# A change to a kernel

A Trainium2 kernel in raw Bass. Each change is traced through the code before it is run; then its result is given, and at the end why.

## The inputs

From the reference program:

~~~python
D_MODEL = 1024
BATCH = 1
SEQ = 256
DEPTH = 2
D_MIX = D_MODEL
D_MLSTM = D_MIX // 2
D_SB = D_MIX - D_MLSTM
H_MLSTM = 4
DH_MLSTM = D_MLSTM // H_MLSTM
H_SB = 8
DH_SB = D_SB // H_SB
CONV_K = 4
MLSTM_CHUNK = 64
SB_BLOCK = 128
P_IN = 4 * D_MLSTM + 2 * H_MLSTM + 3 * D_SB
D_FF_DENSE = 2752
N_EXPERTS = 8
TOP_K = 2
D_FF_EXPERT = 3584
N_DENSE_LAYERS = (DEPTH + 1) // 2
N_MOE_LAYERS = DEPTH // 2
EPS = 1e-6
M_INIT = -1e30
kernel_name = 'hybrid_mlstm_stickbreak_moe'
_drawn_inputs = setup_inputs
def setup_inputs(seed: int = 0) -> dict:
    key = jax.random.key(seed)
    ks = jax.random.split(key, 20)
    f32 = jnp.float32
    nrm = lambda k, shape, fan_in: jax.random.normal(k, shape, f32) * (fan_in ** -0.5)
    return {
        'x': jax.random.normal(ks[0], (BATCH, SEQ, D_MODEL), f32),
        'norm_mix_g': 1.0 + 0.02 * jax.random.normal(ks[1], (DEPTH, D_MODEL), f32),
        'w_in': nrm(ks[2], (DEPTH, D_MODEL, P_IN), D_MODEL),
        'b_igate': 0.1 * jax.random.normal(ks[3], (DEPTH, H_MLSTM), f32),
        'b_fgate': 3.0 + 3.0 * jax.random.uniform(ks[4], (DEPTH, H_MLSTM), f32),
        'conv_w': nrm(ks[5], (DEPTH, CONV_K, 2 * D_MLSTM), CONV_K),
        'conv_b': 0.02 * jax.random.normal(ks[6], (DEPTH, 2 * D_MLSTM), f32),
        'g_mlstm': 1.0 + 0.02 * jax.random.normal(ks[7], (DEPTH, D_MLSTM), f32),
        'g_sb': 1.0 + 0.02 * jax.random.normal(ks[8], (DEPTH, D_SB), f32),
        'w_out': nrm(ks[9], (DEPTH, D_MIX, D_MODEL), D_MIX),
        'norm_ffn_g': 1.0 + 0.02 * jax.random.normal(ks[10], (DEPTH, D_MODEL), f32),
        'ffn_w_gate': nrm(ks[11], (N_DENSE_LAYERS, D_MODEL, D_FF_DENSE), D_MODEL),
        'ffn_w_up': nrm(ks[12], (N_DENSE_LAYERS, D_MODEL, D_FF_DENSE), D_MODEL),
        'ffn_w_down': nrm(ks[13], (N_DENSE_LAYERS, D_FF_DENSE, D_MODEL), D_FF_DENSE),
        'w_router': nrm(ks[14], (N_MOE_LAYERS, D_MODEL, N_EXPERTS), D_MODEL),
        'moe_w_gate': nrm(ks[15], (N_MOE_LAYERS, N_EXPERTS, D_MODEL, D_FF_EXPERT), D_MODEL),
        'moe_w_up': nrm(ks[16], (N_MOE_LAYERS, N_EXPERTS, D_MODEL, D_FF_EXPERT), D_MODEL),
        'moe_w_down': nrm(ks[17], (N_MOE_LAYERS, N_EXPERTS, D_FF_EXPERT, D_MODEL), D_FF_EXPERT),
        'norm_final_g': 1.0 + 0.02 * jax.random.normal(ks[18], (D_MODEL,), f32),
    }
def setup_inputs(seed=0):
    import zlib
    import numpy as np
    out = dict(_drawn_inputs(seed))
    spreads = {}
    factors = {'b_igate': 38.205,
     'conv_b': 3.439,
     'g_mlstm': 2.902,
     'norm_final_g': 8.381,
     'g_sb': 3.972,
     'norm_ffn_g': 3.289}
    for name, (base, spread) in spreads.items():
        noise = np.random.default_rng([zlib.crc32(name.encode()), seed]).standard_normal(out[name].shape)
        drawn = base * np.exp(spread * noise) if base else spread * noise
        out[name] = __import__('jax').numpy.asarray(drawn.astype(out[name].dtype))
    for name, factor in factors.items():
        out[name] = (out[name] * factor).astype(out[name].dtype)
    return out
~~~

## The kernel

This version passes the check below. Parts that the changes do not touch are left out, as marked.

~~~python
from contextlib import ExitStack
import concourse.bass as bass
from concourse import mybir
F32 = mybir.dt.float32
F32R = mybir.dt.float32r
BF16 = mybir.dt.bfloat16
I32 = mybir.dt.int32
U32 = mybir.dt.uint32
ALU = mybir.AluOpType
ACT = mybir.ActivationFunctionType
AX = mybir.AxisListType
P = 128
TT = 2
D = 1024
KC = D // P
# ... lines 16 to 45 left out
SLOTS = 96
# ... lines 47 to 63 left out
def trunk(nc, x, w_in, b_igate, b_fgate, conv_w, conv_b, g_mlstm, g_sb, w_out,
# ... lines 65 to 69 left out
    with ExitStack() as ctx:
# ... lines 71 to 80 left out
        xT_hi = sb("xT_hi", [P, KC, TT * P], F32R)
        xT_lo = sb("xT_lo", [P, KC, TT * P], F32R)
        with nc.sbuf_tensor("shift", [P, HM, 384], F32) as shift:
            pass
        hid_hi = sb("hid_hi", [P, 2, 1024], F32R)
        hid_lo = sb("hid_lo", [P, 2, 1024], F32R)
# ... lines 87 to 141 left out
        ps = ctx.enter_context(nc.psum_tensor("ps", [P, 8, 512], F32))
# ... lines 143 to 156 left out
        o_hi, o_lo = hid_hi[:, 0, 512:], hid_lo[:, 0, 512:]
# ... lines 158 to 167 left out
        def turned(s, half, c):
            bank = (0 if (s, half) == (ROUTE_SEAM, 1) else 2) + c // 2
            return ps[:, bank, TT * P * (c % 2):TT * P * (c % 2 + 1)]
        def first_rows(k):
            return ps[:, GATHER_BANK[k // 2], P * (k % 2):P * (k % 2) + SLOTS]
        def slot_columns(v):
            return v.rearrange("p (c t) -> p c t", t=P)[:, :, 0:SLOTS]
# ... lines 175 to 297 left out
        e_hid_hi = sem("e_hid_hi")
# ... lines 299 to 308 left out
        MIX_SEAM, FFN_SEAM, ROUTE_SEAM = (0, 2), 1, 3
# ... lines 310 to 312 left out
        def _(sp):
# ... lines 314 to 423 left out
            for t in range(TT):
                for c in range(2):
# ... lines 426 to 429 left out
                    cs = slice(512 * c, 512 * c + 512)
# ... lines 431 to 433 left out
        def _(pool):
# ... lines 435 to 541 left out
            routing_op(pool.tensor_tensor(rt[:, 15, :, 0:2], rt[:, 15, :, 0:2], rt[:, 15, :, 2:4],
                                          ALU.subtract))
# ... lines 544 to 577 left out
            table_op(pool.tensor_tensor(before, upto, before, ALU.subtract))
# ... lines 579 to 606 left out
        def _(act):
# ... lines 608 to 614 left out
            def split(i):
# ... lines 616 to 618 left out
                act.activation(whi[:, i % NSPLIT, :], raw[:, i % NRAW, :], ACT.Copy
# ... lines 620 to 626 left out
            def square(u, m):
# ... lines 628 to 637 left out
                cs = slice(512 * c, 512 * c + 512)
# ... lines 639 to 648 left out
            def hT_copy(s, half, to, upto=KC):
                act.wait_ge(hT_ps, 4 * (s - 1) + 2 * half + TT)
                for c in range(min(4, upto - 4 * half)):
# ... lines 652 to 654 left out
                    act.activation(to[:, k, :], turned(s, half, c), ACT.Copy,
                                   scale=gT[:, s, k:k + 1]).then_inc(hT_hi_ready, 1)
            def rb_copy(s):
                act.wait_ge(rb_ps, s // 2 + 1)
                act.activation(rb[:], ps[:, 5, 0:256], ACT.Copy).then_inc(rb_ready, 1)
            def xT_copy_half(q, half, bank):
                for t in range(TT):
                    act.wait_ge(xT_ps, 2 * q + t + 1)
                    act.activation(xT_hi[:, 4 * half:4 * half + 4, t * P:(t + 1) * P],
                                   ps[:, bank + t, :].rearrange("p (c t) -> p c t", t=P), ACT.Copy
                                   ).then_inc(xT_hi_ready, 1)
            def seam(s):
                square(s, 0)
                square(s, 1)
                hT_copy(s, 0, xT_hi)
# ... lines 670 to 673 left out
                hT_copy(s, 1, xT_hi)
            def mixer(l):
                n, q, s = MIX_BASE[l], 2 * l, MIX_SEAM[l]
                if l == 0:
                    def xT_high(k0, k1):
                        for k in range(k0, k1):
                            act.activation(xT_hi[:, k, :], xT_f[:, k, :], ACT.Copy,
                                           scale=gT[:, s, k:k + 1]).then_inc(hT_hi_ready, 1)
                    def high_part(i, c0, c1, ready):
                        act.activation(whi[:, i, c0:c1], raw[:, i, c0:c1], ACT.Copy).then_inc(ready, 1)
# ... lines 684 to 711 left out
                    act.activation(wif_hi, wif[:], ACT.Copy).then_inc(wif_hi_ready, 1)
# ... lines 713 to 722 left out
                def evacuate(b):
                    act.wait_ge(piece_used, n + 2 * b + 2)
                    bank = ps[:, 2 * (b % 2):2 * (b % 2) + 2, :]
# ... lines 726 to 730 left out
                    for t in range(TT):
                        if b == VM:
                            ins = act.activation(vm[:, t, :, 0:DHM],
                                                 bank[:, t, :].rearrange("p (h d) -> p h d", h=HM),
                                                 ACT.Copy, scale=rstd[:, t:t + 1])
                        else:
                            ins = act.activation((om if b == OM else vs)[:, t, :], bank[:, t, :],
                                                 ACT.Copy, scale=rstd[:, t:t + 1])
# ... lines 739 to 747 left out
                def gate_columns():
                    act.wait_ge(gcol_ps, l + 1)
                    v = ps[:, 6, 64:80].rearrange("p (m t h) -> p m t h", m=2, t=TT)
                    act.activation(acol[:], v[:, 0], ACT.Copy).then_inc(gcol, 1)
                    act.activation(emcol[:], v[:, 1], ACT.Exp, scale=-1.0).then_inc(gcol, 1)
                def decays(hd):
# ... lines 754 to 756 left out
                    for j, s in ((0, slice(0, 256)), (1, slice(256, 384))):
                        act.activation(decay[:, hd, s], shift[:, hd, s], ACT.Exp,
                                       bias=acol[:, j, hd:hd + 1]).then_inc(decay_ready, 1)
                def numerators(hd):
                    act.wait_ge(num_ps, 4 * l + hd + 1)
                    v = ps[:, HEAD_BANK[hd], 0:260].rearrange("p (t d) -> p t d", t=TT)
                    act.activation(y[:, :, hd * P:(hd + 1) * P], v[:, :, 0:P], ACT.Copy
                                   ).then_inc(num_out, 1)
                    act.activation(den[:, :, hd:hd + 1], v[:, :, P:P + 1], ACT.Copy
# ... lines 766 to 770 left out
                def soft(p):
# ... lines 772 to 779 left out
                    if p < 3:
                        act.wait_ge(softp_ready, 4 * l + p + 1)
                        act.activation(soft_hi, softp[:], ACT.Copy).then_inc(soft_hi_ready, 1)
# ... lines 783 to 786 left out
                def pair_rows(p):
                    act.wait_ge(av_ps, 4 * l + p + 1)
                    c = 512 + p * P
                    act.activation(y[:, :, c:c + P], ps[:, 7, 0:256].rearrange(
                        "p (t d) -> p t d", t=TT), ACT.Copy).then_inc(av_out, 1)
# ... lines 792 to 847 left out
            tables("silu_and_others")
            def gate_silu(f, last_piece, width=512):
                act.wait_ge(piece_used, last_piece)
                if f == 0:
                    act.wait_ge(rstd_ready, FFN_SEAM + 1)
                else:
                    act.wait_ge(prod_ready, loop.at("half", TT * f))
                for t in range(TT):
                    act.activation(silu[:, 512 * t:512 * t + width], ps[:, t, 0:width], ACT.Silu,
                                   scale=rstd[:, t:t + 1]).then_inc(sil_ready, 1)
            def hid_high_dense(f, width=512):
                for t in range(TT):
                    act.wait_ge(dense_hidT, loop.at("half", TT * f + t + 1))
                    act.activation(hid_hi[:, f % 2, 512 * t:512 * t + width], ps[:, 2 + t, 0:width],
                                   ACT.Copy).then_inc(hid_hi_ready, 1)
            n = FFN_BASE
            for i in range(4):
                split_upto(n + i + 3)
                if i == 1:
                    gate_silu(0, n + 2)
            for f in range(1, DENSE_FULL):
                for i in range(6):
                    split_upto(n + 4 + 6 * (f - 1) + i + 3)
                    if i == 0:
                        hid_high_dense(f - 1)
                    if i == 1:
                        gate_silu(f, n + gate_piece(f, 1) + 1)
            n += 6 * DENSE_FULL - 2
            hid_high_dense(DENSE_FULL - 1)
            for i in range(4):
                split_upto(n + i + 3)
                if i == 1:
                    gate_silu(DENSE_FULL, n + 2, TAIL)
                    tables("sqrt_and_others")
                if i == 2:
                    hid_high_dense(DENSE_FULL, 2 * P)
            mixer(1)
            s = ROUTE_SEAM
            square(s, 0)
            square(s, 1)
            hT_copy(s, 0, xT_f)
            square(s, 2)
            root(s, 0)
            hT_copy(s, 1, xT_f, ROUTE_ACT)
            square(s, 3)
            root(s, 1)
            split_upto(MOE_BASE + 2)
            tables("exp_and_others")
            act.wait_ge(rexp_in, 1)
            act.activation(rt[:, 10, :, 0:1], rt[:, 9, :, 0:1], ACT.Exp).then_inc(rexp, 1)
            tables("silu_and_others")
            n = MOE_BASE
            def gathered(o):
                for half in range(2):
                    act.wait_ge(xg_ps, loop.at("half", 2 * o + half + 1))
                    act.activation(xT_hi[:, 4 * half:4 * half + 4, 0:SLOTS], slot_columns(ps[:, 2 + half, :]),
                                   ACT.Copy).then_inc(xg_hi_ready, 1)
            def scatter_matrix():
                act.wait_ge(scatT_ps, loop.at("job", 2 - E))
                act.activation(scatT[0:SLOTS], ps[0:SLOTS, 6, 0:256].rearrange("p (t c) -> p t c", t=TT),
                               ACT.Copy).then_inc(scatT_ready, 1)
            def e_silu(i, f):
                act.wait_ge(piece_used, loop.at("piece", n + i + 1))
                act.activation(silu[0:SLOTS, 0:512], ps[0:SLOTS, 2 * (f % 2), :], ACT.Silu
                               ).then_inc(e_sil, 1)
            def hid_high(f):
                act.wait_ge(e_hidT, loop.at("block", f + 1))
                if f >= 2:
                    act.wait_ge(piece_used, loop.at("piece", n + down_piece(f - 2, 1, EB) + 1))
                act.activation(slot_columns(hid_hi[:, f % 2, 0:512]), slot_columns(ps[:, 4 + f % 2, :]),
                               ACT.Copy).then_inc(e_hid_hi, 1)
            def rest_of_job(then_next):
                for i in range(4, JOB_PIECES + (4 if then_next else 0)):
                    if i == JOB_PIECES - 4:
                        hid_high(EB - 1)
                    if then_next or i + NSPLIT < JOB_PIECES:
                        split(n + i + NSPLIT)
                    if i == JOB_PIECES - 4 and not then_next:
                        tables("sqrt_and_others")
                    for f in range(1, EB):
                        if i == gate_piece(f, 1):
                            hid_high(f - 1)
                            act.wait_ge(e_prod, loop.at("block", f))
                            e_silu(i, f)
                    if i == JOB_PIECES - 3 and then_next:
                        gathered(1)
                    if i == JOB_PIECES - 1 and then_next:
                        for c in range(2):
                            if c == 0:
                                act.wait_ge(o_sum, loop.at("job", 1))
                            else:
                                act.wait_ge(piece_used, loop.at("piece", n + JOB_PIECES))
                            act.activation(o_rows[0:SLOTS, c, :], ps[0:SLOTS, 6 + c, :], ACT.Copy
                                           ).then_inc((o_copied, o_free)[c], 1)
                        act.wait_ge(o_copied, loop.at("job", 1))
                        act.wait_ge(o_free, loop.at("job", 2))
                        act.dma_start(o_by_slot[bass.ds(loop.reg * SLOTS, SLOTS), :]
                                      .rearrange("p (b c) -> p b c", b=2), o_rows[0:SLOTS]
                                      ).then_inc(o_stored, 16)
                    if i == JOB_PIECES + 3:
                        e_silu(i, 0)
                        act.wait_ge(o_stored, loop.at("stored", 16))
            def rows_of_job_behind():
                for c in range(2):
                    if c == 0:
                        act.wait_ge(o_sum, loop.at("job", 0))
                    else:
                        act.wait_ge(piece_used, loop.at("piece", n))
                    act.activation((o_hi, o_plain)[c][0:SLOTS], ps[0:SLOTS, 6 + c, :], ACT.Copy
                                   ).then_inc(o_hi_ready, 1)
            def start_of_job(first=False):
                if first:
                    for k in range(KC):
                        if k % 2 == 0:
                            act.wait_ge((xg_first, xg_ps)[k // 2 % 2], k // 4 + 1)
                        act.activation(xT_hi[:, k, 0:SLOTS], first_rows(k), ACT.Copy,
                                       scale=gT[:, ROUTE_SEAM, k:k + 1]).then_inc(xg_first_hi, 1)
                else:
                    gathered(0)
                    scatter_matrix()
                for i in range(4):
                    split(n + i + NSPLIT)
                e_silu(3, 0)
            start_of_job(first=True)
            with act.Fori(0, E - 1) as j:
                loop.reg, loop.per = j, PER_JOB
                rest_of_job(then_next=True)
            loop.reg = E - 1
            scatter_matrix()
            rest_of_job(then_next=False)
            act.wait_ge(table_ready, 1)
            jobs = act.value_load(table_i[0:1, EXTRA:EXTRA + 1], min_val=E, max_val=JOBS)
            with act.Fori(E, JOBS) as j:
                with act.If(j < jobs):
                    loop.reg = j
                    rows_of_job_behind()
                    tables("silu_and_others")
                    for i in range(NSPLIT):
                        split(n + i)
                    start_of_job()
# ... lines 988 to 998 left out
        def _(dve):
# ... lines 1000 to 1011 left out
            def split(i):
                dve.wait_ge(hi_ready, loop.at("piece", i + 1))
                dve.tensor_tensor(wlo[:, i % NSPLIT, :], raw[:, i % NRAW, :],
                                  whi[:, i % NSPLIT, :].bitcast(F32), ALU.subtract).then_inc(lo_ready, 1)
# ... lines 1016 to 1020 left out
            def norm_rows():
                dve.wait_ge(gain_in[0], gains_in[6])
                for t in range(TT):
# ... lines 1024 to 1026 left out
                    for c in range(2):
                        cs = slice(512 * c, 512 * c + 512)
# ... lines 1029 to 1040 left out
            def hT_rest(s, half):
                for c in range(4):
# ... lines 1043 to 1045 left out
                    dve.scalar_tensor_tensor(xT_lo[:, k, :], turned(s, half, c), gT[:, s, k:k + 1],
                                             xT_hi[:, k, :].bitcast(F32), ALU.mult, ALU.subtract
# ... lines 1048 to 1057 left out
            def xT_rest_half(q, half, bank):
                for t in range(TT):
                    dve.wait_ge(xT_hi_ready, 2 * q + t + 1)
                    v = slice(4 * half, 4 * half + 4), slice(t * P, (t + 1) * P)
                    dve.tensor_tensor(xT_lo[:, v[0], v[1]],
                                      ps[:, bank + t, :].rearrange("p (c t) -> p c t", t=P),
                                      xT_hi[:, v[0], v[1]].bitcast(F32), ALU.subtract
                                      ).then_inc(xT_ready, 1)
            def mixer(l):
# ... lines 1067 to 1071 left out
                if l == 0:
                    def xT_low(k0, k1):
                        for k in range(k0, k1):
                            dve.wait_ge(hT_hi_ready, k + 1)
                            dve.scalar_tensor_tensor(xT_lo[:, k, :], xT_f[:, k, :], gT[:, s, k:k + 1],
                                                     xT_hi[:, k, :].bitcast(F32), ALU.mult,
                                                     ALU.subtract).then_inc(hT_ready, 1)
                    def low_part(i, c0, c1, ready):
                        dve.tensor_tensor(wlo[:, i, c0:c1], raw[:, i, c0:c1],
                                          whi[:, i, c0:c1].bitcast(F32), ALU.subtract
# ... lines 1082 to 1102 left out
                    dve.tensor_tensor(wif_lo, wif[:], wif_hi.bitcast(F32), ALU.subtract
# ... lines 1104 to 1109 left out
                def evacuate(b):
                    dve.wait_ge(piece_used, n + 2 * b + 2)
                    dve.wait_ge(rb_ready, l + 1)
                    bank = ps[:, 2 * (b % 2):2 * (b % 2) + 2, :].rearrange(
                        "p b (c t) -> p (b c) t", t=256)
                    if b == QS:
                        ins = dve.scalar_tensor_tensor(qsT[:], bank, DHS ** -0.5, token_scale(4),
                                                       ALU.mult, ALU.mult)
                    else:
                        g = b - QM
                        to = ksT[:] if b == KS else qkp[:, 4 * g:4 * g + 4, 3:259]
                        ins = dve.tensor_tensor(to, bank, token_scale(4), ALU.mult)
# ... lines 1122 to 1157 left out
                def gate_rows():
                    dve.wait_ge(flog, l + 1)
                    own(dve.scalar_tensor_tensor(rows[5], rows[1], 0.0, rows[4],
                                                 ALU.min, ALU.subtract))
                    own(dve.tensor_tensor_scan(rows[2], ones[0:HM, 0:1].to_broadcast([HM, 256]), rows[5], 0.0,
                                               ALU.mult, ALU.add))
                    own(dve.tensor_tensor(rows[6], rows[0], rows[2], ALU.subtract))
# ... lines 1165 to 1176 left out
                def soft(p):
# ... lines 1178 to 1183 left out
                    if p < 3:
                        dve.wait_ge(soft_hi_ready, 3 * l + p + 1)
                        dve.tensor_tensor(soft_lo, softp[:], soft_hi.bitcast(F32), ALU.subtract
# ... lines 1187 to 1254 left out
                for t in range(TT):
                    for hd in range(HM):
                        s = slice(hd * P, (hd + 1) * P)
# ... lines 1258 to 1281 left out
            def hidden(f):
                dve.wait_ge(piece_used, loop.at("piece", FFN_BASE + gate_piece(f, 1) + 3))
                for t in range(TT):
                    v = slice(512 * t, 512 * t + 512)
# ... lines 1286 to 1288 left out
            def hid_low_dense(f, width=512):
                for t in range(TT):
                    dve.wait_ge(hid_hi_ready, loop.at("half", TT * f + t + 1))
                    v = slice(512 * t, 512 * t + width)
                    dve.tensor_tensor(hid_lo[:, f % 2, v], ps[:, 2 + t, 0:width],
                                      hid_hi[:, f % 2, v].bitcast(F32), ALU.subtract
# ... lines 1295 to 1325 left out
                if i == 1:
                    dve.wait_ge(piece_used, n + 2)
                    tail_hidden()
            hid_low_dense(DENSE_FULL, 2 * P)
            mixer(1)
            s = ROUTE_SEAM
            def split_half(i, part):
                if part == 0:
                    dve.wait_ge(hi_ready, i + 1)
                c = slice(PIECE // 2 * part, PIECE // 2 * (part + 1))
                ins = dve.tensor_tensor(wlo[:, i % NSPLIT, c], raw[:, i % NRAW, c],
                                        whi[:, i % NSPLIT, c].bitcast(F32), ALU.subtract)
                if part == 0:
                    own(ins)
                else:
                    ins.then_inc(lo_ready, 1)
            add_row(MOE_BASE, s, 0)
            add_row(MOE_BASE, s, 1)
            split_half(MOE_BASE + 1, 0)
            add_row(MOE_BASE, s, 2)
            split_half(MOE_BASE + 1, 1)
            done[0] = MOE_BASE + 2
            add_row(MOE_BASE, s, 3)
            dve.wait_ge(hT_ps, 4 * (s - 1) + 2 + TT)
            for k in range(ROUTE_ACT, KC):
                dve.tensor_scalar(xT_f[:, k, :], turned(s, 1, k - 4), gT[:, s, k:k + 1], None, ALU.mult
                                  ).then_inc(hT_ready, 1)
            for t in range(TT):
                dve.wait_ge(route_ps, t + 1)
                own(dve.max(out=rt[:, 1, t], in_=ps[:, 4 + 2 * t, 0:E]))
                own(dve.max_index(out=top_i[:, t], in_max=rt[:, 1, t], in_values=ps[:, 4 + 2 * t, 0:E]))
                own(dve.tensor_scalar(rt[:, 3, t], iota_e[:], top_i[:, t, 0:1], None, ALU.is_equal))
                dve.scalar_tensor_tensor(picks_b[:, t], iota_e[:], top_i[:, t, 1:2], rt[:, 3, t],
                                         ALU.is_equal, ALU.add).then_inc(chosen, 1)
                if t == 0:
                    reciprocals(s)
            def first_slots(t):
                dve.wait_ge(count_ps, t + 1)
                dve.wait_ge(chosen, t + 1)
                own(dve.scalar_tensor_tensor(job_pos[:, t, 0:E], ps[:, (5, 7)[t], 8 * t:8 * t + 8], 1.0,
                                             picks_b[:, t], ALU.add, ALU.mult))
                dve.tensor_scalar(slots[:, t, 0:SLOTS], iota[:, 0:SLOTS], job_pos[:, t, 0:1], rstd[:, t:t + 1],
                                  ALU.is_equal, ALU.mult).then_inc(slots_ready, 1)
            first_slots(0)
            own(dve.tensor_tensor(rt[:, 0, :, 0:1], rt[:, 1, :, 1:2], rt[:, 1, :, 0:1], ALU.subtract))
            dve.tensor_tensor(rt[:, 9, :, 0:1], rt[:, 0, :, 0:1],
                              rstd[:].rearrange("p (t o) -> p t o", o=1), ALU.mult
                              ).then_inc(rexp_in, 1)
            first_slots(1)
            n = MOE_BASE
            def one_hot(o):
                if o == 1:
                    dve.wait_ge(xg_ps, 2)
                elif loop.reg is not None:
                    dve.wait_ge(scatT_ps, loop.at("job", 1 - E))
                for t in range(TT):
                    at = job_pos[:, t, bass.ds(loop.reg, 1)] if loop.reg is not None and o == 0 \
                        else job_pos[:, t, (0, E - 1)[o]:(1, E)[o]]
                    dve.tensor_scalar(slots[:, t, 0:SLOTS], iota[:, 0:SLOTS], at, None, ALU.is_equal
                                      ).then_inc(slots_ready, 1)
            def gathered(o):
                for half in range(2):
                    dve.wait_ge(xg_hi_ready, loop.at("half", 2 * o + half - 1))
                    c = slice(4 * half, 4 * half + 4)
                    dve.tensor_tensor(xT_lo[:, c, 0:SLOTS], slot_columns(ps[:, 2 + half, :]),
                                      xT_hi[:, c, 0:SLOTS].bitcast(F32), ALU.subtract
                                      ).then_inc(xg_ready, 1)
            def hid_low(f):
                dve.wait_ge(e_hid_hi, loop.at("block", f + 1))
                dve.tensor_tensor(slot_columns(hid_lo[:, f % 2, 0:512]), slot_columns(ps[:, 4 + f % 2, :]),
                                  slot_columns(hid_hi[:, f % 2, 0:512].bitcast(F32)), ALU.subtract
                                  ).then_inc(e_hid, 1)
            def e_product(f, o=0):
                dve.wait_ge(e_sil, loop.at("block", f + 1 + EB * o))
                dve.tensor_tensor(prod[0:SLOTS, 0:512], silu[0:SLOTS, 0:512], ps[0:SLOTS, 2 * (f % 2) + 1, :],
                                  ALU.mult).then_inc(e_prod, 1)
            def add_job_behind():
                dve.wait_ge(o_hi_ready, loop.at("half", 1))
                dve.tensor_tensor(o_lo[0:SLOTS], ps[0:SLOTS, 6, :], o_hi[0:SLOTS].bitcast(F32), ALU.subtract
                                  ).then_inc(o_ready, 1)
                dve.wait_ge(job_done, loop.at("job", 0))
                dve.wait_ge(picked_added, 4)
                for c in range(2):
                    for t in range(TT):
                        m = TT * c + t
                        dve.wait_ge(scat_ps, loop.at("part", m + 1))
                        ht = h[:, t, 512 * c:512 * c + 512]
                        w = job_w[:, t, bass.ds(loop.reg - 1, 1)]
                        ins = dve.scalar_tensor_tensor(ht, ps[:, 2 + 2 * t + c, :], w, ht,
                                                       ALU.mult, ALU.add)
                        ins.then_inc(part_done[m] if m < 2 * TT - 1 else job_done, 1)
            def exp_sums():
                dve.wait_ge(rexp, 1)
                own(dve.tensor_scalar(rt[:, 11, :, 0:1], rt[:, 10, :, 0:1], 1.0, None, ALU.add))
                dve.reciprocal(rt[:, 11, :, 0:1], rt[:, 11, :, 0:1]).then_inc(exp_summed, 1)
            def count_extras():
                own(dve.tensor_scalar(ovf[:, 2], ps[:, 7, 16:24], float(SLOTS), None, ALU.is_gt))
                own(dve.scalar_tensor_tensor(ovf[:, 0], ps[:, 7, 16:24], float(2 * SLOTS), ovf[:, 2],
                                             ALU.is_gt, ALU.add))
                dve.tensor_tensor_scan(ovf[:, 1], ones[:, 0:E], ovf[:, 0], 0.0, ALU.mult, ALU.add
                                       ).then_inc(extras_counted, 1)
            def counters():
                dve.memset(ssq[:, 0:1], 0.0).then_inc(job_done, E)
                for m in range(2 * TT - 1):
                    dve.memset(ssq[:, m + 1:m + 2], 0.0).then_inc(part_done[m], E - 1)
                dve.memset(ssq_eps[:], 0.0).then_inc(o_free, 1)
                dve.memset(msc[:, 0, 0:1], 0.0).then_inc(o_hi_ready, 2 * E)
                dve.memset(msc[:, 1, 0:1], 0.0).then_inc(scat_ps, 2 * TT * E)
            def routed_rows(t):
                dve.wait_ge(gain_in[1], gains_in[5])
                dve.scalar_tensor_tensor(y[:, t, :], h[:, t, :], rstd[:, t:t + 1], gains[:, 1, :],
                                         ALU.mult, ALU.mult).then_inc(y_ready, 1)
            def add_picked(k):
                t, c = k // 2, k % 2
                dve.wait_ge(picked_in, 16 * 2 * TT)
                dve.wait_ge(pick_w_ready, 1)
                if c:
                    dve.wait_ge(picked_added, k)
                dve.scalar_tensor_tensor(h[:, t, :], picked[t][c], pick_w[:, t, c:c + 1], h[:, t, :],
                                         ALU.mult, ALU.add).then_inc(picked_added, 1)
            def rest_of_job(then_next, with_picks=False):
                for i in range(4, JOB_PIECES + (4 if then_next else 0)):
                    if i == JOB_PIECES - 4:
                        hid_low(EB - 1)
                    for f in range(1, EB):
                        if i == gate_piece(f, 1) + 2:
                            dve.wait_ge(piece_used, loop.at("piece", n + i + 1))
                            e_product(f)
                    if then_next or i + NSPLIT < JOB_PIECES:
                        split(n + i + NSPLIT)
                    for f in range(1, EB):
                        if i == gate_piece(f, 1):
                            hid_low(f - 1)
                    if i == JOB_PIECES - 3 and then_next:
                        gathered(1)
                    if with_picks and i in (15, 21, 27, 33):
                        add_picked((i - 15) // 6)
                    if i == JOB_PIECES + 3:
                        e_product(0, 1)
            def start_of_job(first=False):
# ... lines 1466 to 1469 left out
                else:
                    for k in range(KC):
                        if k % 2 == 0:
                            dve.wait_ge(xg_first_hi, k + 2)
                        ins = dve.scalar_tensor_tensor(
                            xT_lo[:, k, 0:SLOTS], first_rows(k), gT[:, ROUTE_SEAM, k:k + 1],
                            xT_hi[:, k, 0:SLOTS].bitcast(F32), ALU.mult, ALU.subtract)
# ... lines 1477 to 1486 left out
            dve.tensor_tensor(rt[:, 8], picks_b[:], rt[:, 3], ALU.subtract).then_inc(picked_second, 1)
# ... lines 1488 to 1511 left out
        def _(pe):
            loop = Loop()
            def passes(acc, x_hi, x_lo, w_hi, w_lo, start, stop, weights_move):
                for m, (a, b) in enumerate(((x_hi, w_hi), (x_lo, w_hi), (x_hi, w_lo))):
                    lhs, rhs = (a, b) if weights_move else (b, a)
                    ins = pe.matmul(acc, lhs, rhs, start=start and m == 0, stop=stop and m == 2,
                                    skip_group_check=True)
                return ins
# ... lines 1520 to 1523 left out
            def keep_busy(n, bank):
                for _ in range(n):
                    pe.matmul(ps[:, bank, 0:P], zero_b[:], zero_b[:], start=True, stop=True,
                              skip_group_check=True)
            def transpose_y(tiles, half, t, bank):
                pe.wait_ge(y_ready, tiles + t + 1)
                for c in range(4):
                    c0 = 512 * half + c * P
                    ins = pe.transpose(ps[:, bank + t, c * P:(c + 1) * P], y[:, t, c0:c0 + P],
# ... lines 1533 to 1543 left out
            def first_group_out(hi, lo):
                for m, (w, x) in enumerate(((hi, xT_hi), (hi, xT_lo), (lo, xT_hi))):
# ... lines 1546 to 1555 left out
            def first_columns_out(i, half, s):
# ... lines 1557 to 1559 left out
                for two in range(2):
# ... lines 1561 to 1567 left out
                    for c, k in order:
                        acc = ps[:, c // 2, 256 * (c % 2):256 * (c % 2) + 256]
                        kk = 4 * half + k
                        if c == 0:
                            pe.wait_ge(hT_ready, 8 * s + kk + 1)
# ... lines 1573 to 1576 left out
                        ins = passes(acc, xT_hi[:, kk, :], xT_lo[:, kk, :],
# ... lines 1578 to 1584 left out
            def second_columns_out(i, bank):
                hi, lo = (v[:, i % NSPLIT, :].rearrange("p (k n) -> p k n", k=4) for v in (whi, wlo))
                for two in range(2):
                    pe.wait_ge((part_lo[2], lo_ready)[two], (1, i + 1)[two])
                    for c in range(4):
                        acc = ps[:, bank + c // 2, 256 * (c % 2):256 * (c % 2) + 256]
                        for k in (2 * two, 2 * two + 1):
                            ins = passes(acc, xT_hi[:, k, :], xT_lo[:, k, :],
# ... lines 1593 to 1628 left out
            def columns_out(i, half, bank, between=None):
                hi, lo = piece(i, 4)
                for c in range(4):
                    acc = ps[:, bank + c // 2, 256 * (c % 2):256 * (c % 2) + 256]
                    for k in range(4):
                        kk = 4 * half + k
                        ins = passes(acc, xT_hi[:, kk, :], xT_lo[:, kk, :],
# ... lines 1636 to 1641 left out
            def tokens_out(i, half, bank, between=None):
                hi, lo = piece(i, 4)
                for t in range(TT):
                    s = slice(t * P, (t + 1) * P)
                    for k in range(4):
                        kk = 4 * half + k
                        ins = passes(ps[:, bank + t, :], xT_hi[:, kk, s], xT_lo[:, kk, s],
# ... lines 1649 to 1653 left out
            def two_rows_out(i, hi_of, lo_of, first, last, chunks=(0, 1), tiles=(0, 1), seam=None):
# ... lines 1655 to 1658 left out
                for m, (t, c) in enumerate(order):
                    s = slice(c * 512, (c + 1) * 512)
                    for kk in chunks:
                        ins = passes(ps[:, 4 + 2 * t + c, :], hi_of(kk, t), lo_of(kk, t),
                                     hi[:, kk, s], lo[:, kk, s], start=first and kk == 0,
                                     stop=last and kk == 1, weights_move=True)
# ... lines 1665 to 1670 left out
            def mixer(l):
                n, q, s = MIX_BASE[l], 2 * l, MIX_SEAM[l]
                def gates():
# ... lines 1674 to 1676 left out
                    for k in range(KC):
                        w = wif_hl[:, l, HM * k:HM * k + 3 * FG + HM]
                        for m, v in enumerate((xT_hi, xT_lo)):
# ... lines 1680 to 1716 left out
                def pair_scores(p):
                    if p == 0:
                        pe.wait_ge(cols_out, 4 * l + 2)
                    heads = [(slice(64 * a, 64 * a + 64), ps[:, 4 + a, :]) for a in range(2)]
# ... lines 1721 to 1731 left out
                def pair_values(p):
# ... lines 1733 to 1737 left out
                    for a in range(2):
                        s = slice(64 * (2 * p + a), 64 * (2 * p + a) + 64)
                        o0, o1 = slice(64 * a, 64 * a + 64), slice(P + 64 * a, P + 64 * a + 64)
# ... lines 1741 to 1780 left out
                def out_rows(i, chunks=(0, 1), tiles=(0, 1)):
                    c0 = 2 * OUT_PIECES[i]
                    two_rows_out(n + 2 * BLOCKS + i,
                                 lambda kk, t: xT_hi[:, c0 + kk, t * P:(t + 1) * P],
                                 lambda kk, t: xT_lo[:, c0 + kk, t * P:(t + 1) * P],
# ... lines 1786 to 1810 left out
            def first_tokens_out(i, half, s):
                hi, lo = piece(i, 4)
                for two in range(2):
                    for t, k in ((t, 2 * two + j) for t in range(TT) for j in range(2)):
                        kk = 4 * half + k
                        ts = slice(t * P, (t + 1) * P)
                        if t == 0:
                            pe.wait_ge(hT_ready, 8 * s + kk + 1)
                        ins = passes(ps[:, t, :], xT_hi[:, kk, ts], xT_lo[:, kk, ts],
# ... lines 1820 to 1851 left out
            def down(i, f, between=None):
                pe.wait_ge(hid_ready, TT * (f + 1))
                for half in range(2):
                    def part(v):
                        hv = v[:, f % 2, :].rearrange("p (t k c) -> p t k c", t=TT, k=4)
                        return lambda kk, t: hv[:, t, 2 * half + kk, :]
                    two_rows_out(i + half, part(hid_hi), part(hid_lo), first=f == 0 and half == 0,
# ... lines 1859 to 1868 left out
            for half in range(2):
# ... lines 1870 to 1872 left out
                for t in range(TT):
                    ts = slice(t * P, (t + 1) * P)
                    for k in range(4):
                        kk = 4 * half + k
                        ins = passes(ps[:, t, 0:2 * TAIL], xT_hi[:, kk, ts], xT_lo[:, kk, ts],
# ... lines 1878 to 1885 left out
            hv = [v[:, DENSE_FULL % 2, :].rearrange("p (t k c) -> p t k c", t=TT, k=4)
                  for v in (hid_hi, hid_lo)]
            for m in range(4):
                c, t = m // TT, m % TT
                cs = slice(c * 512, (c + 1) * 512)
                for kk in range(2):
                    ins = passes(ps[:, 4 + 2 * t + c, :], hv[0][:, t, kk, :], hv[1][:, t, kk, :],
                                 hi[:, kk, cs], lo[:, kk, cs], start=False, stop=kk == 1,
# ... lines 1894 to 1908 left out
                                 skip_group_check=True)
            transpose_h(s, 1, 0)
            pe.wait_ge(small_in, SMALL)
            pe.wait_ge(wr_ready, 1)
            for k in range(2):
                for t in range(TT):
                    logits(k, t)
            transpose_h(s, 1, 1)
            for k in range(2, 4):
                for t in range(TT):
                    logits(k, t)
            for t in range(TT):
                for k in range(4, KC - 1):
                    logits(k, t)
                logits(KC - 1, t).then_inc(route_ps, 1)
            def count(t):
                keep_busy(BEFORE_CHOICES[t], 1)
                pe.wait_ge(chosen, t + 1)
                ch = picks_b[:, t]
                pe.matmul(ps[:, (5, 7)[t], 8 * t:8 * t + 8], tri[:], ch, start=t == 0, stop=True,
                          skip_group_check=True)
                if t == 0:
                    pe.matmul(ps[:, 7, 8:16], ones_b[:], ch, start=True, stop=False,
                              skip_group_check=True)
                pe.matmul(ps[:, 7, 16:24], ones_b[:], ch, start=False, stop=t == 1,
                          skip_group_check=True).then_inc(count_ps, 1)
            count(0)
            count(1)
            keep_busy(BEFORE_SLOTS, 1)
            n = MOE_BASE
            def first_gather():
                for t in range(TT):
                    pe.wait_ge(slots_ready, t + 1)
                    for c in range(KC):
                        ins = pe.matmul(first_rows(c), h[:, t, c * P:(c + 1) * P], slots[:, t, 0:SLOTS],
                                        start=t == 0 and c % 2 == 0, stop=t == 1, skip_group_check=True)
                        if t == 1 and c % 2 == 1:
                            ins.then_inc(xg_ps if c % 4 == 3 else xg_first, 1)
            def gather(o):
                if o:
                    pe.wait_ge(x_slots_in, loop.at("stored", 16))
                else:
                    pe.wait_ge(slots_ready, loop.at("tile", 6 - 2 * E))
                for c in range(KC):
                    if o:
                        ins = pe.transpose(ps[:, 2 + c // 4, P * (c % 4):P * (c % 4) + SLOTS],
                                           x_slots[0:SLOTS, c * P:(c + 1) * P],
                                           ident[0:SLOTS, 0:SLOTS])
                    for t in range(TT if o == 0 else 0):
                        ins = pe.matmul(ps[:, 2 + c // 4, P * (c % 4):P * (c % 4) + SLOTS],
                                        y[:, t, c * P:(c + 1) * P], slots[:, t, 0:SLOTS],
                                        start=t == 0, stop=t == 1, skip_group_check=True)
                    if c % 4 == 3:
                        ins.then_inc(xg_ps, 1)
            def scatter_matrix():
                for t in range(TT):
                    ins = pe.transpose(ps[0:SLOTS, 6, t * P:(t + 1) * P], slots[:, t, 0:SLOTS], ident[:])
                ins.then_inc(scatT_ps, 1)
            def product(i, bank, gathering=None, first=False):
                for half in range(2):
                    if gathering is not None and not first:
                        pe.wait_ge(xg_ready, loop.at("half", 2 * gathering + half + 1))
                    hi, lo = piece(n + i + half, 4)
                    for k in range(4):
                        kk = 4 * half + k
                        if first and k < 3:
# ... lines 1975 to 1981 stand in the diff
            def hid_transpose(f):
                pe.wait_ge(e_prod, loop.at("block", f + 1))
                if f >= 2:
                    pe.wait_ge(e_hid, loop.at("block", f - 1))
                for k in range(4):
                    ins = pe.transpose(ps[:, 4 + f % 2, k * P:k * P + SLOTS],
                                       prod[0:SLOTS, k * P:(k + 1) * P], ident[0:SLOTS, 0:SLOTS])
                ins.then_inc(e_hidT, 1)
            def down_piece_job(f, half):
                hi, lo = piece(n + down_piece(f, half, EB), 2)
                last = f == EB - 1 and half == 1
                order = [(kk, c) for kk in range(2) for c in range(2)]
# ... lines 1994 to 2002 stand in the diff
                    if last and (kk, c) == (1, 0):
                        ins.then_inc(o_sum, 1)
                ins.then_inc(piece_used, 1)
            def down_job(f):
                pe.wait_ge(e_hid, loop.at("block", f + 1))
                down_piece_job(f, 0)
                if f == EB - 2:
                    hid_transpose(EB - 1)
                down_piece_job(f, 1)
            def scatter():
                pe.wait_ge(o_ready, loop.at("job", 2 - E))
                for t in range(TT):
                    bank = ps[:, 2 + 2 * t, :]
                    pe.matmul(bank, scatT[0:SLOTS, t, :], o_hi[0:SLOTS], start=True, stop=False,
                              skip_group_check=True)
                    pe.matmul(bank, scatT[0:SLOTS, t, :], o_lo[0:SLOTS], start=False, stop=True,
                              skip_group_check=True).then_inc(scat_ps, 1)
                pe.wait_ge(o_hi_ready, loop.at("half", 4))
                for t in range(TT):
                    pe.matmul(ps[:, 3 + 2 * t, :], scatT[0:SLOTS, t, :].bitcast(F32), o_plain[0:SLOTS],
                              start=True, stop=True, skip_group_check=True).then_inc(scat_ps, 1)
            def start_of_job(first=False):
                if first:
                    first_gather()
                else:
                    gather(0)
                    scatter_matrix()
                product(0, 0, gathering=0, first=first)
                product(2, 1)
            def rest_of_job(then_next):
                for f in range(1, EB):
                    if f >= 2:
                        pe.wait_ge(e_prod, loop.at("block", f - 1))
                    product(gate_piece(f, 0), 2 * (f % 2))
                    hid_transpose(f - 1)
                    product(gate_piece(f, 0) + 2, 2 * (f % 2) + 1)
                    if f == 1 and then_next:
                        pe.wait_ge(o_free, loop.at("job", 1))
                    elif f == 1:
                        pe.wait_ge(scatT_ready, loop.at("job", 2 - E))
                    down_job(f - 1)
                if then_next:
                    gather(1)
                down_job(EB - 1)
                if then_next:
                    product(JOB_PIECES, 0, gathering=1)
                    product(JOB_PIECES + 2, 1)
                else:
                    scatter()
            start_of_job(first=True)
            with pe.Fori(0, E - 1) as j:
                loop.reg, loop.per = j, PER_JOB
                rest_of_job(then_next=True)
            loop.reg = E - 1
            pe.wait_ge(slots_ready, 2 * TT)
            pe.wait_ge(o_free, E)
            scatter_matrix()
            rest_of_job(then_next=False)
            pe.wait_ge(table_ready, 1)
            jobs = pe.value_load(table_i[0:1, EXTRA:EXTRA + 1], min_val=E, max_val=JOBS)
            with pe.Fori(E, JOBS) as j:
                with pe.If(j < jobs):
                    loop.reg = j
                    pe.wait_ge(job_done, loop.at("job", 1))
                    start_of_job()
                    rest_of_job(then_next=False)
# ... lines 2069 to 2105 left out
~~~

## The check

Each version is built for the chip and then run in the instruction-level simulator with its race detector on. The run must end, and the outputs must be finite and agree with the reference within bounds. A version can fail by a data race, a semaphore race, a deadlock, NaN or inf, wrong values, a read of memory that it has not written, or a refusal by the build. The simulator fills memory that was never written with NaN and refuses most reads of bytes that still belong to an earlier tile.

## Change 1, to the kernel above

~~~diff
--- before.py
+++ after.py
@@ -1975,7 +1975,7 @@
                             pe.wait_ge(xg_first_lo, 3 * half + k + 1)
                         elif first:
                             pe.wait_ge(xg_ready, half + 1)
-                        ins = passes(ps[0:SLOTS, bank, :], xT_hi[:, kk, 0:SLOTS], xT_lo[:, kk, 0:SLOTS],
+                        ins = passes(ps[:, bank, :], xT_hi[:, kk, 0:P], xT_lo[:, kk, 0:P],
                                      hi[:, k, :], lo[:, k, :], start=half == 0 and k == 0,
                                      stop=half == 1 and k == 3, weights_move=True)
                     ins.then_inc(piece_used, 1)
@@ -1994,9 +1994,9 @@
                 if last:
                     order = [(kk, c) for c in range(2) for kk in range(2)]
                 for kk, c in order:
-                    hs = slice((2 * half + kk) * P, (2 * half + kk) * P + SLOTS)
+                    hs = slice((2 * half + kk) * P, (2 * half + kk + 1) * P)
                     s = slice(c * 512, (c + 1) * 512)
-                    ins = passes(ps[0:SLOTS, 6 + c, :], hid_hi[:, f % 2, hs], hid_lo[:, f % 2, hs],
+                    ins = passes(ps[:, 6 + c, :], hid_hi[:, f % 2, hs], hid_lo[:, f % 2, hs],
                                  hi[:, kk, s], lo[:, kk, s],
                                  start=f == 0 and half == 0 and kk == 0,
                                  stop=last and kk == 1, weights_move=True)
~~~

### Trace

1. Hunk by hunk.
 - Hunk 1, `product`: output goes from `ps[0:SLOTS, bank, :]` to `ps[:, bank, :]` (banks 0 to 3). The stationary operand goes from columns 0:96 of `xT_hi`/`xT_lo` to 0:128.
 - Hunk 2, `down_piece_job`: `hs` grows from 96 to 128 columns per chunk of `hid_hi`/`hid_lo`.
 - Same hunk and function: output goes from 96 to 128 partitions in banks 6 and 7. No semaphore, wait or increment moves.

2. Shapes. With `weights_move=True` the stationary is `x` [128, 128], the moving operand is `hi[:, k, :]` of 512 columns, and the output is [128, 512]. The stationary limit is 128x128 and 512 fp32 is one 2 KiB bank, so both are legal. In `hs`, half=0, kk=0 gives 0:128, half=0, kk=1 gives 128:256, and half=1, kk=1 gives 384:512. The top stays below `o_hi = hid_hi[:, 0, 512:]`, so the output-row views are not touched.

3. Do the added columns alter rows 0..95? A matmul computes `lhsT.T @ rhs`: stationary column j makes output partition j only. Columns 96..127 feed partitions 96..127. The contraction stays on the 128 partitions, so rows 0..95 are unchanged.

4. Who reads partitions 96..127 of the results? `e_silu` reads `ps[0:SLOTS, 2 * (f % 2), :]`, `e_product` reads `ps[0:SLOTS, ...+1, :]`, and the transposes take `prod[0:SLOTS, ...]`. `o_rows`, `o_hi`, `o_plain` and `o_lo` all read `ps[0:SLOTS, 6.., :]`. None reads the junk.

5. Were xT columns 96..127 written? The job writers cover only 0:SLOTS: `xT_hi[:, k, 0:SLOTS]` and its `xT_lo` twin. Earlier, `hT_copy(s, 0, xT_hi)`/`hT_copy(s, 1, xT_hi)` write all 256 columns for every k at the FFN seam, and `hT_rest` writes `xT_lo[:, k, :]`. The mixer's `xT_copy_half` and `xT_rest_half` also cover both token tiles. These are finite values. The route seam goes to `xT_f`. Any hidden view in these columns would be in left-out lines.

6. Were hid columns 96..127 written? In the dense layer `hid_high_dense` writes `hid_hi[:, f % 2, 512*t:512*t+512]` for both parities, and `hid_low_dense` does the same for `hid_lo`. Chunk 0 of f=0 is covered at 96..127, and chunk 3 at 480..511. All bytes were written.

7. Does `shift` disturb this? It is allocated and released just before `hid_hi`, so 4*384*4 = 6144 bytes probably lie under `hid_hi` elements 0..1535, that is parity 0 entirely and parity 1 up to 511. `mixer(1)` runs after the dense layer, so columns 96..127 may hold `shift` values. Its writer is left out. `decays` feeds it to Exp, and a mask filler there may be large and negative. A filler near -1e30 times weights around 0.02 to 0.1 over 128 terms and several chunks stays far below 3.4e38. As arithmetic alone, an infinite filler would give inf or NaN only in rows 96..127. The bytes are initialised; whether the simulator attributes them to `shift` rather than `hid_hi` is the remaining doubt, since the two names share the address by the kernel's own arrangement.

8. Ordering of the stale bytes. `decays` on ACT consumes `shift` in mixer 1, ACT later does `hid_high` and increments `e_hid_hi`, DVE waits on it and increments `e_hid`, and PE does `pe.wait_ge(e_hid, ...)` in `down_job`. The last `shift` producer precedes the `e_hid` increment, so the chain reaches PE. The xT stale writes precede mixer 1's own matmuls on PE. No job-time writer touches columns 96..127, so no new overwrite of a pending read appears.

9. PSUM quadrant 3. Could another engine be in partitions 96..127 of a written bank, with only that quadrant free before? The whole-partition readers include `gathered` on banks 2 and 3, `add_job_behind` on banks 2 to 5, `first_rows`, and `count_extras` on bank 7. Each already shares quadrants 0..2 with the old matmuls, so the existing waits (`xg_ready`, `job_done`, `o_free`) had to separate them. Readers of `0:SLOTS` never enter quadrant 3.

10. Accumulation bits. `start=half == 0 and k == 0` and `start=f == 0 and half == 0 and kk == 0` now also clear quadrant 3 of their own bank. A start clears the whole bank on the written quadrants; each bank holds a single group here. Scatter, gather and transposes restart their banks with their own start or overwrite, so added bits in quadrant 3 do not leak.

11. Weighing. No failure is found. The riskiest new access is `hid_hi[:, f % 2, hs]` at columns 96..127, over bytes reused by `shift`; `hid_high_dense` initialised them and the `[0:SLOTS]` reads keep the product out of every result. The forecast is a pass, with residual risk in ownership of the overlaid bytes.

Verdict before the run: it passes the check (chance of passing: 83 in 100).

### Result

The version read memory that it had not written, or went out of bounds.

~~~text
RuntimeError: Attempt to read data for sbuf tensor hid_hi (id: 15) accessed memory that's potentially conflicting with
  - shift (line 83, 
~~~

## Trying a fix

Step 7's remaining doubt is the fault: the message, cut after "line 83", names `hid_hi` and overlaid `shift`. The widened `hs` reads columns 96..127, which jobs never rewrite. Step 6's dense writes precede `mixer(1)`. Each job must write 128 columns into both `hid_hi` and `hid_lo`.

~~~diff
--- before.py
+++ after.py
@@ -915,5 +915,5 @@
                 if f >= 2:
                     act.wait_ge(piece_used, loop.at("piece", n + down_piece(f - 2, 1, EB) + 1))
-                act.activation(slot_columns(hid_hi[:, f % 2, 0:512]), slot_columns(ps[:, 4 + f % 2, :]),
+                act.activation(hid_hi[:, f % 2, 0:512], ps[:, 4 + f % 2, :],
                                ACT.Copy).then_inc(e_hid_hi, 1)
             def rest_of_job(then_next):
@@ -1393,6 +1393,6 @@
             def hid_low(f):
                 dve.wait_ge(e_hid_hi, loop.at("block", f + 1))
-                dve.tensor_tensor(slot_columns(hid_lo[:, f % 2, 0:512]), slot_columns(ps[:, 4 + f % 2, :]),
-                                  slot_columns(hid_hi[:, f % 2, 0:512].bitcast(F32)), ALU.subtract
+                dve.tensor_tensor(hid_lo[:, f % 2, 0:512], ps[:, 4 + f % 2, :],
+                                  hid_hi[:, f % 2, 0:512].bitcast(F32), ALU.subtract
                                   ).then_inc(e_hid, 1)
             def e_product(f, o=0):
@@ -1985,6 +1985,7 @@
                     pe.wait_ge(e_hid, loop.at("block", f - 1))
                 for k in range(4):
-                    ins = pe.transpose(ps[:, 4 + f % 2, k * P:k * P + SLOTS],
-                                       prod[0:SLOTS, k * P:(k + 1) * P], ident[0:SLOTS, 0:SLOTS])
+                    ins = pe.matmul(ps[:, 4 + f % 2, k * P:(k + 1) * P],
+                                    prod[0:SLOTS, k * P:(k + 1) * P], ident[0:SLOTS, :],
+                                    start=True, stop=True, skip_group_check=True)
                 ins.then_inc(e_hidT, 1)
             def down_piece_job(f, half):
~~~

Multiplying 96 rows of `prod` by `ident[0:SLOTS, :]` transposes them and yields zeros in columns 96..127. `hid_high` and `hid_low` then write all 512 columns before `e_hid` releases `down_job`, with unchanged counts. Each matmul restarts its bank but overwrites disjoint columns, as `gather(0)` does. The likely float32 types of `prod` and `ident`, and left-out users of the `hid_lo` gaps or later `xT` columns, are the remaining risks; a pass is likely. Chance of passing: 84 in 100.

The patched version passed the check.

The run confirms the cure for the build and simulator; the patched version was not run on a chip. The widening stays, and `hid_transpose` gives up its transpose for an identity matmul. "Each job must write 128 columns" is too strong: one ordered clearing after the last use of `shift` could also serve. The message names `hid_hi`, so an overlay of `hid_lo` is not shown. No hunk was tested alone.

## Why change 1 failed

The check refuses most reads of bytes that still belong to an earlier tile, finite or not. Before the change, `hs` stopped after `SLOTS` columns, the same columns that `hid_high` and `hid_low` filled through `slot_columns`, so each read met bytes that its own job had written.

The checker objects to whose bytes are read, not to their values: by `lhsT.T @ rhs` the added columns make output partitions that the printed readers leave alone. The chip case was not run.

The trace in hindsight. Step 7 reached the place: it laid `shift` under `hid_hi`, noted that `mixer(1)` follows the dense layer, and named ownership as the remaining doubt. Step 11 then took that older write as enough: its "No failure is found" and its forecast of a pass, resting on "`hid_high_dense` initialised them", are false.

Step 6's "All bytes were written" answers a different question: the most recent writer matters, not any earlier one. The printed order pointed to trouble: `hid_high_dense(DENSE_FULL, 2 * P)`, then `mixer(1)`, whose `decays` reads `shift[:, hd, s]` and so likely follows a fresh write in a left-out line, then `hid_high` through `slot_columns`.

Steps 3 and 4 hold and explain why the values would be harmless, but harmless values do not answer an ownership check. Step 8's ordering does not hand the bytes back to `hid_hi` either. The patched version does so by writing whole 128-column chunks before `e_hid` lets `down_job` read them.

To carry over. When a read is widened past what its current writer fills, find the last writer of the added bytes under any name, including a tensor released at the same address; for this checker an older write under the right name is not enough.
